# Token model stack: mixer, 32-expert MoE, HGRN, attention and feed-forward layers

A Trainium2 kernel in Tile, and a series of changes to it. Each change is traced through the code, then its result is given.

The residual `h` of 512 tokens by 1024 features stays in SBUF, and most dense products split each operand into a rounded `H` and a remainder `L` and sum three matmuls in PSUM. In `moe`, `logits` transposes router logits into the PSUM tiles of `pl`, `choose` picks two experts per token on VectorE, and matmuls of one-hots rank the tokens per expert. For each of eight groups, `gather` builds 256 slots (four experts of 64), `mlp` runs two experts at a time on the two 64-row halves, and `scatter` adds the results to `h`. Expert weights arrive by `nc.sync` DMA in rotating slots; tokens beyond an expert's 64 slots go through `mlp1`, once at `g == 5` and then in a dynamic loop. Tile's dependency tracking and the slots of each tag order the engines.

## The inputs

The reference program's inputs, by name, type and shape:

~~~text
x: float32 [1, 512, 1024]
norm1_g: float32 [1, 1024]
w_in: float32 [1, 1024, 3080]
conv_qk: float32 [1, 4, 1024]
b_igate: float32 [1, 4]
b_fgate: float32 [1, 4]
g_mlstm_out: float32 [1, 512]
g_gmlp_v: float32 [1, 512]
w_spatial: float32 [1, 8, 128, 128]
b_spatial: float32 [1, 8, 128]
g_gmlp_out: float32 [1, 512]
w_out: float32 [1, 1024, 1024]
norm2_g: float32 [1, 1024]
w_router_group: float32 [1, 1024, 4]
b_router_group: float32 [1, 4]
w_router_expert: float32 [1, 1024, 32]
b_router_expert: float32 [1, 32]
w_gate: float32 [1, 32, 1024, 512]
w_up: float32 [1, 32, 1024, 512]
w_down: float32 [1, 32, 512, 1024]
final_g: float32 [1024]
norm_mix_2: float32 [2, 1024]
norm_ffn_2: float32 [2, 1024]
hgrn_w_in_2: float32 [1, 1024, 4096]
hgrn_lb_logits_2: float32 [3, 1024]
hgrn_out_norm_2: float32 [1, 128]
hgrn_w_out_2: float32 [1, 1024, 1024]
attn_w_qkv_2: float32 [1, 1024, 4608]
attn_w_out_2: float32 [1, 1536, 1024]
ffn_w_in_2: float32 [2, 1024, 5632]
ffn_w_down_2: float32 [2, 2816, 1024]
final_norm_2: float32 [1024]
~~~

## The kernel

This version passes the check below. Parts that the changes do not touch are left out, as marked.

~~~python
from contextlib import ExitStack
import math
import numpy as np
import concourse.bass as bass
import concourse.tile as tile
from concourse import mybir
import concourse._compat as _compat
def _warn_once_fixed(msg, *args, **kwargs):
    pass
_compat.warn_once_per_call_stack = _warn_once_fixed
_compat.log.warn_once_per_call_stack = _warn_once_fixed
FT = mybir.dt.float32
FR = mybir.dt.float32r
BF = mybir.dt.bfloat16
I32 = mybir.dt.int32
AF = mybir.ActivationFunctionType
OP = mybir.AluOpType
AX = mybir.AxisListType
ET = mybir.EngineType
PSUM = bass.MemoryType.PSUM
EPS = 1e-6
MAGIC = float(0x5F3759DF)
def unit_list(ws):
    return [(w, u) for w in ws for u in range(2)]
class Kern:
    def __init__(s, tc, a):
        s.tc, s.nc, s.a = tc, tc.nc, a
        s.slot = 0
    def rsqrt(s, ss, scale, n, out=None):
        v, sm = s.nc.vector, s.small
        m = sm.tile([128, n], FT, name=f"rs_m{n}")
        v.tensor_scalar(m, ss, scale, EPS, op0=OP.mult, op1=OP.add)
        if out is None:
            y = sm.tile([128, n], FT, name=f"rs_y{n}")
# ... lines 35 to 38 left out
        t = sm.tile([128, n], FT, name=f"rs_t{n}")
# ... lines 40 to 47 left out
    def evac_split(s, H, L, src, g=None):
        if g is None:
            s.nc.scalar.copy(H, src)
            s.nc.vector.tensor_sub(L, src, H.bitcast(FT))
        else:
            s.nc.scalar.activation(H, src, AF.Copy, scale=g)
            s.nc.vector.scalar_tensor_tensor(L, src, g, H.bitcast(FT), op0=OP.mult, op1=OP.subtract)
    def wload(s, src):
        tag = s.slots[s.slot % len(s.slots)]
        s.slot += 1
        if tag is None:
            w = []
            for i, nm in enumerate(("wH", "wL")):
                t = s.whl.tile([128, 1024], FR, name=nm)
                t = t.bitcast(FT)
                s.nc.sync.dma_start(t, src[:, i * 1024:(i + 1) * 1024])
                w.append(t)
            return w
        pool, tag = tag
        w = pool.tile([128, 2048], FT, name="raw", tag=tag, bufs=1)
        s.nc.sync.dma_start(w, src)
        return w
    def wgain(s, src):
        pool, tag = s.slots[s.slot % len(s.slots)]
        s.slot += 1
        w = pool.tile([128, 2048], FT, name="raw", tag=tag, bufs=1)
        return s.row_bcast(w[:, 0:1024], src, 1024)
    def part(s, w, k):
        if isinstance(w, list):
            w, k = w[k // 2], k % 2
        return w[:, k * 512:(k + 1) * 512]
    def wsplit(s, w, u, g=None):
        with s.tc.high_priority(offset=s.ahead):
            H = s.whl.tile([128, 1024], FR, name="wH")
            L = s.whl.tile([128, 1024], FR, name="wL")
            if g is None:
                s.evac_split(H, L, w[:, u * 1024:(u + 1) * 1024])
            else:
                for k in range(2):
                    s.evac_split(H[:, k * 512:(k + 1) * 512], L[:, k * 512:(k + 1) * 512],
                                 w[:, u * 1024 + k * 512:u * 1024 + (k + 1) * 512], g[:, k:k + 1])
        return H, L
    def split_x(s):
        H = s.xp.tile([128, 8, 512], FR, name="xH")
        L = s.xp.tile([128, 8, 512], FR, name="xL")
        return H, L
    def transpose_rows(s, h, i, x, halves=(0, 4)):
        nc = s.nc
        for k in halves:
            ps = s.ps.tile([128, 4, 128], FT, name="aux")
            for kk in range(4):
                nc.tensor.transpose(ps[:, kk, :], h[:, i, (k + kk) * 128:(k + kk + 1) * 128], s.ident)
            sl = (slice(None), slice(k, k + 4), slice(i * 128, (i + 1) * 128))
            s.evac_split(x[0][sl], x[1][sl], ps)
    def row_scales(s, h, rc, i, c=None):
        nc = s.nc
        c = i if c is None else c
        sq = s.junk.tile([128, 1024], BF, name="junk")
        ss = s.small.tile([128, 1], FT, name="ss")
        nc.scalar.activation(sq, h[:, i], AF.Square, accum_out=ss)
        s.rsqrt(ss, 1.0 / 1024, 1, out=rc[:, c:c + 1])
    def spread(s, rc, pool):
        ps = s.ps.tile([128, 4, 128], FT, name="aux")
        for i in range(4):
            s.nc.tensor.transpose(ps[:, i], rc[:, i:i + 1].to_broadcast([128, 128]), s.ident)
        rb = pool.tile([128, 512], FT, name="rb")
        s.nc.scalar.copy(rb, ps.rearrange("p a b -> p (a b)"))
        return rb
    def norm_x(s, h):
        x = s.split_x()
        rc = s.small.tile([128, 4], FT, name="rc", bufs=2)
        with s.tc.high_priority(offset=400):
            for i in range(4):
                s.transpose_rows(h, i, x)
        for i in range(4):
            s.row_scales(h, rc, i)
        return x, rc
    def col(s, pool, src, n, name):
        t = pool.tile([128, n], FT, name=name)
        s.nc.scalar.dma_start(t, src)
        return t
    def dense(s, units, act, token_major, ks=None, blocks=False, g=None, order=None, pre=None):
        nc = s.nc
        out = []
        for _ in range(4):
            o = s.pm.tile([128, 512], FT, name="mm")
# ... lines 134 to 136 left out
        W = dict(pre or {})
        def split(ui):
            if ui not in W:
                w, u = units[ui]
                W[ui] = s.wsplit(w, u, None if g is None else g[:, 2 * ui:2 * ui + 2])
            return W[ui]
        seen = [0] * 4
        for k, j in order or [(k, j) for k in range(n) for j in range(4)]:
            H, L = split(k // 2)
            ka = k if ks is None else ks[k]
            c = (k % 2) * 512
            if token_major:
# ... lines 149 to 151 left out
            else:
                c += j * 128
                lH, lL, rH, rL = H[:, c:c + 128], L[:, c:c + 128], aH[:, ka], aL[:, ka]
                ops = ((lH, rH), (lH, rL), (lL, rH))
            for p, (l, r) in enumerate(ops):
                nc.tensor.matmul(out[j], l, r, start=(seen[j] == 0 and p == 0), stop=(seen[j] == n - 1 and p == 2))
            seen[j] += 1
        return out
    def add_h(s, h, i, n, o, rc=None):
        hs = h[:, i, n * 512:(n + 1) * 512]
        with s.tc.high_priority(offset=s.evac):
            if rc is None:
                s.nc.vector.tensor_add(hs, o, hs)
            else:
                s.nc.vector.scalar_tensor_tensor(hs, o, rc[:, i:i + 1], hs, op0=OP.mult, op1=OP.add)
    def out_rows(s, h, w, act, k0=0, rc=None):
        nc = s.nc
        W = [s.wsplit(w, n) for n in range(2)]
        aH, aL = act
        for i in range(4):
            js = slice(i * 128, (i + 1) * 128)
            for n in range(2):
                o = s.pm.tile([128, 512], FT, name="mm")
                H, L = W[n]
                for k in range(2):
                    ws = slice(k * 512, (k + 1) * 512)
                    for p, (l, r) in enumerate(((aH, H), (aH, L), (aL, H))):
                        nc.tensor.matmul(o, l[:, k0 + k, js], r[:, ws], start=(k == 0 and p == 0), stop=(k == 1 and p == 2))
                s.add_h(h, i, n, o, rc)
    def out_half(s, h, n, w, act, ks, rc=None, tiles=False):
        order = [(k, i) for i in range(4) for k in range(4)] if tiles else None
        o = s.dense(unit_list([w]), act, True, ks=ks, order=order)
        for i in range(4):
            s.add_h(h, i, n, o[i], rc)
    def row_bcast(s, t, src, n):
        s.nc.scalar.dma_start(t, bass.AP(tensor=src.tensor, offset=src.offset, ap=[[0, 128], [1, n]]))
        return t
    def bcast(s, pool, src, n, tag="big", bufs=3):
        t = pool.tile([128, n], FT, name="bc", tag=tag, bufs=bufs)
        return s.row_bcast(t, src, n)
def mixer(s, h, later):
# ... lines 193 to 202 left out
    rc = s.small.tile([128, 4], FT, name="rc", bufs=2)
# ... lines 204 to 207 left out
    cv = cst.tile([128, 8, 4], FT, name="cv")
    nc.scalar.dma_start(cv, a["conv"])
    wif = s.wk.tile([128, 8, 128], FT, name="wif", tag="big", bufs=2)
    nc.scalar.dma_start(wif, a["w_if"])
    bif = cst.tile([4, 2], FT, name="bif")
    nc.scalar.dma_start(bif, a["b_if"])
    gv = s.bcast(cst, a["g_gmlp_v"], 512, "gv", 1)
    gy = cst.tile([128, 8], FT, name="gy")
    nc.scalar.dma_start(gy, a["g_y"])
    bs = cst.tile([128, 8], FT, name="bs")
    nc.scalar.dma_start(bs, a["b_sp"])
    wsp = cst.tile([128, 8, 128], FT, name="wsp")
    nc.scalar.dma_start(wsp, a["w_sp"])
    sel = cst.tile([36, 4, 128], FR, name="sel")
# ... lines 222 to 224 left out
    va = cst.tile([128, 4, 4, 130], FT, name="va")
# ... lines 226 to 231 left out
    qk = cst.tile([128, 8, 512], FT, name="qk")
    xp = s.wk.tile([128, 2, 515], FT, name="xpad", tag="big", bufs=2)
    v.memset(xp[:, :, 0:3], 0.0)
    for c in range(2):
        o = s.dense(unit_list([s.wload(a["w_in"][2 * c + 2 + i]) for i in range(2)]), x, False, g=g1)
        for j in range(4):
# ... lines 238 to 240 left out
            acc = s.wk.tile([128, 512], FT, name="t2")
# ... lines 242 to 246 left out
    wH = s.whl.tile([128, 8, 128], FR, name="wH")
    wL = s.whl.tile([128, 8, 128], FR, name="wL")
    for k in range(8):
        s.evac_split(wH[:, k], wL[:, k], wif[:, k], g1[:, k:k + 1])
    gp = s.pm.tile([128, 512], FT, name="mm")
    for k in range(8):
        for p, (l, r) in enumerate(((wH, x[0]), (wH, x[1]), (wL, x[0]))):
            nc.tensor.matmul(gp, l[:, k], r[:, k], start=(k == 0 and p == 0), stop=(k == 7 and p == 2))
    ir = cst.tile([4, 512], FT, name="ir")
    lf = cst.tile([4, 512], FT, name="lf")
# ... lines 257 to 259 left out
    ab = s.wk.tile([4, 512], FT, name="row")
    v.tensor_scalar(ab, lf, 0.0, None, op0=OP.min)
    t = s.wk.tile([4, 512], FT, name="row")
# ... lines 263 to 266 left out
    M = cst.tile([4, 512], FT, name="M")
    v.tensor_tensor_scan(M, lf, ir, 0.0, op0=OP.add, op1=OP.max)
    ones = s.wk.tile([4, 512], FT, name="row")
    v.memset(ones, 1.0)
    rowA, colB = [], cst.tile([128, 4, 4], FT, name="colB")
    pc = s.ps.tile([128, 8, 4], FT, name="aux")
    for J in range(4):
        n = 512 - 128 * J
        r = s.wk.tile([4, 512], FT, name="rowA", tag="row")[:, :n]
        v.tensor_tensor_scan(r, ones[:, :n], lf[:, 128 * J:], 0.0, op0=OP.mult, op1=OP.add)
        cb = s.wk.tile([4, 128], FT, name="cb")
        v.tensor_sub(cb, ir[:, 128 * J:128 * J + 128], r[:, 0:128])
        v.tensor_sub(r, r, M[:, 128 * J:])
        rs = cst.tile([36, n], FR, name=f"rowA{J}")
# ... lines 281 to 286 left out
    eM = cst.tile([128, 4, 4], FT, name="eM")
    nc.scalar.activation(eM, pc[:, 4:8], AF.Exp, scale=-1.0)
    so = cst.tile([128, 4, 512], FT, name="so")
# ... lines 290 to 293 left out
    nq = cst.tile([128, 4, 4], FT, name="nq")
    for hd in range(4):
        PT = []
        for J in range(4):
            n = 512 - 128 * J
            S = s.ps.tile([128, 512], FT, name="aux")
            nc.tensor.matmul(S[:, :n], qk[:, 4 + hd, 128 * J:128 * J + 128], qk[:, hd, 128 * J:], start=True, stop=True)
            R = s.ps.tile([128, 512], FT, name="aux")
            nc.tensor.matmul(R[:, :n], sel[:, hd], rowA[J], start=True, stop=True)
            E = s.wk.tile([128, 512], FT, name="t2")
# ... lines 304 to 306 left out
            pt = s.wk.tile([128, n], FT, name=f"pt{J}")
            v.scalar_tensor_tensor(pt, S[:, :n], 128.0 ** -0.5, E[:, :n], op0=OP.mult, op1=OP.mult)
            PT.append(pt)
        for I0 in (0, 2):
            N = s.ps.tile([128, 2, 130], FT, name="aux")
# ... lines 312 to 317 left out
    vg = cst.tile([128, 4, 512], FT, name="vg")
    o = s.dense(unit_list([s.wload(a["w_in"][8 + i]) for i in range(2)]), x, True, g=g1)
    vss = cst.tile([128, 4], FT, name="vss")
    for i in range(4):
        nc.scalar.activation(vg[:, i], o[i], AF.Gelu_apprx_tanh, scale=rc[:, i:i + 1])
        sq = s.wk.tile([128, 512], FT, name="t2")
# ... lines 324 to 327 left out
    u = cst.tile([128, 4, 512], FT, name="u")
# ... lines 329 to 331 left out
    aq = cst.tile([128, 4, 4], FT, name="aq")
# ... lines 333 to 336 left out
    zss = cst.tile([128, 4, 4], FT, name="zss")
    zz = so
    for i in range(4):
        sq = s.wk.tile([128, 512], FT, name="t2")
# ... lines 341 to 348 left out
    for g in range(8):
        gs = slice(g * 64, (g + 1) * 64)
        mx = s.ps.tile([128, 4, 64], FT, name="aux")
        nc.tensor.matmul(mx, wsp[:, g], vg[:, :, gs], start=True, stop=True)
        v.scalar_tensor_tensor(u[:, :, gs], mx, bs[:, g:g + 1], u[:, :, gs], op0=OP.add, op1=OP.mult)
    gss = cst.tile([128, 4, 8], FT, name="gss")
    for i in range(4):
        sq = s.wk.tile([128, 512], FT, name="t2")
# ... lines 357 to 362 left out
    def y_T(src, k0):
        for e in range(4):
            ps = s.ps.tile([128, 512], FT, name="aux")
            for i in range(4):
                nc.tensor.transpose(ps[:, i * 128:(i + 1) * 128], src[:, i, e * 128:(e + 1) * 128], s.ident)
            s.evac_split(yT[0][:, k0 + e], yT[1][:, k0 + e], ps, gy[:, k0 + e:k0 + e + 1])
    def out_part(k0):
        for n in range(2):
            s.out_half(h, n, s.wload(a["w_out"][(k0 // 4) * 2 + n]), yT, [k0, k0 + 1, k0 + 2, k0 + 3], tiles=(k0 == 4 and n == 1))
    yT = s.split_x()
    y_T(zz, 0)
# ... lines 374 to 376 left out
def pack_mixer(I):
    c = np.ascontiguousarray
    w = I["w_in"][0]
    def half(cols):
        return c(w[:, cols].reshape(2, 4, 128, 512).transpose(0, 2, 1, 3).reshape(2, 128, 2048))
    order = [slice(1024, 1536), slice(0, 512), slice(512, 1024), slice(1536, 2048), slice(2568, 3080), slice(2056, 2568)]
    d = {}
    d["w_in"] = np.concatenate([half(o) for o in order])
    wif = np.zeros((128, 8, 128), np.float32)
    wif[:, :, 0:4] = w[:, 2048:2052].reshape(8, 128, 4).transpose(1, 0, 2)
# ... lines 387 to 402 left out
NE, CAP, NB = 32, 64, 16
def moe_tables(s):
    nc, a, v, rt = s.nc, s.a, s.nc.vector, s.rt
    g2 = s.col(rt, a["norm2_g"], 8, "g2")
    wr = rt.tile([128, 8, 36], FT, name="wr")
    nc.scalar.dma_start(wr, a["w_rt"])
    brt = rt.tile([128, 36], FT, name="brt")
    nc.scalar.dma_start(brt, bass.AP(tensor=a["b_rt"].tensor, offset=a["b_rt"].offset, ap=[[0, 128], [1, 36]]))
    tab = rt.tile([128, 3, 128], FT, name="tab")
    nc.scalar.dma_start(tab, a["moe_tab"])
    io = rt.tile([128, 512], FT, name="io")
    nc.scalar.dma_start(io, a["iota512"])
    order = rt.tile([128, 2, 128], BF, name="order")
# ... lines 416 to 420 left out
def moe(s, h, tables, early):
    nc, a, tc = s.nc, s.a, s.tc
    v = nc.vector
    mo, wk, late = s.mo, s.wk, s.late
    g2, wr, brt, tab, io, order = tables
    row, ids = tab[:, 0], tab[:, 1, 0:4]
    strict, ones = order[:, 0], order[:, 1]
    def T(name, *shape, p=128, dt=FT):
        t = mo.tile([p, *shape], dt, name=name)
        return t
    rc = s.small.tile([128, 4], FT, name="rc", bufs=2)
    pl = []
    for b0, b1 in ((0, 2), (2, 4), (4, 4)):
        if b1 > b0:
            t = s.pm.tile([128, 4, 36], FT, name="dn", bufs=4)
            pl += [t] * (b1 - b0)
    def logits(i):
        xt = wk.tile([128, 8, 128], FT, name="xt", tag=("oh1", "ohs")[i % 2], bufs=1)
        for k in (0, 4):
            ps = s.ps.tile([128, 4, 128], FT, name="aux")
            for kk in range(4):
                nc.tensor.transpose(ps[:, kk, :], h[:, i, (k + kk) * 128:(k + kk + 1) * 128], s.ident)
            if k == 0:
                nc.scalar.copy(xt[:, k:k + 4], ps)
            else:
                v.tensor_copy(xt[:, k:k + 4], ps)
        lt = s.ps.tile([36, 128], FT, name="aux")
        for k in range(8):
            nc.tensor.matmul(lt, wr[:, k], xt[:, k], start=(k == 0), stop=(k == 7))
        lc = wk.tile([36, 128], FT, name="lc", tag="sg", bufs=2)
        nc.scalar.copy(lc, lt)
        nc.tensor.transpose(pl[i][:, i], lc, s.ident[0:36, 0:36])
        s.row_scales(h, rc, i)
    lg, pen, l1 = T("lg", 4, 36), T("pen", 4, 4), T("l1", 4, 32)
    A = T("A", 4, 32, dt=BF)
    gm, og, gf = T("gm", 4), T("ge", 4, 4), T("gf", 4)
    E = T("E", 2, 4, 32)
    m1, E1, f1 = T("m1", 4), E[:, 0], T("f1", 4)
    m2, E2, f2 = T("m2", 4), E[:, 1], T("f2", 4)
    gl = lg[:, :, 0:4]
    def choose(i0, n):
        ts = slice(i0, i0 + n)
        def wide(x, k):
            return x[:, ts, None].to_broadcast([128, n, k])
        def mix(dst, x, c, k, t, op0, op1):
            if n == 1:
                v.scalar_tensor_tensor(dst[:, 0], x[:, 0], c[:, ts], t, op0=op0, op1=op1)
            else:
                v.tensor_tensor(dst, x, wide(c, k), op=op0)
                v.tensor_tensor(dst, dst, t[:, None, :].to_broadcast([128, n, k]), op=op1)
        def first_max(x, k, order, m, e, f):
            e = e[:, ts]
            v.tensor_reduce(m[:, ts], x, axis=AX.X, op=OP.max)
            mix(e, x, m, k, order, OP.is_equal, OP.mult)
            v.tensor_reduce(f[:, ts], e, axis=AX.X, op=OP.max)
            v.tensor_tensor(e, e, wide(f, k), op=OP.is_equal)
        mix(lg[:, ts], pl[i0][:, ts], rc, 36, brt, OP.mult, OP.add)
        first_max(gl[:, ts], 4, row[:, 96:100], gm, og, gf)
        v.tensor_scalar(pen[:, ts], og[:, ts], -1.0, 1e30, op0=OP.add, op1=OP.mult)
        l = l1[:, ts]
        v.tensor_tensor(l.rearrange("p i (g e) -> p i g e", g=4),
                        lg[:, ts, 4:36].rearrange("p i (g e) -> p i g e", g=4),
                        pen[:, ts, :, None].to_broadcast([128, n, 4, 8]), op=OP.add)
        first_max(l, 32, row[:, 64:96], m1, E1, f1)
        v.scalar_tensor_tensor(l, E1[:, ts], -2e30, l, op0=OP.mult, op1=OP.add)
        first_max(l, 32, row[:, 64:96], m2, E2, f2)
        v.tensor_add(A[:, ts], E1[:, ts], E2[:, ts])
    xnH = mo.tile([128, 4, 1024], FR, name="xnH")
    xnL = mo.tile([128, 4, 1024], FR, name="xnL")
    def halves(i):
        nc.scalar.copy(xnH[:, i], h[:, i])
        nc.gpsimd.tensor_sub(xnL[:, i], h[:, i], xnH[:, i].bitcast(FT))
    def warm(n):
        pw = s.pm.tile([128, 512], FT, name="gu", bufs=2)
        for i in range(n):
            nc.tensor.matmul(pw, xnH[:, 2, 0:128], xnH[:, 2, 0:512], start=True, stop=True)
    with tc.high_priority(offset=s.logits_first):
        for i in range(4):
            logits(i)
            if i < 3:
                halves(i)
            if i == 2 - 1:
                choose(0, 2)
            if i == 4 - 1:
                choose(2, 4 - 2)
    if 4 < 4:
        choose(4, 4 - 4)
    halves(3)
    warm(24)
    pr = s.ps.tile([128, 5, 32], FT, name="aux")
    for i in range(4):
        for j in range(i + 1):
            nc.tensor.matmul(pr[:, i], strict if j == i else ones, A[:, j], start=(j == 0), stop=(j == i))
    for j in range(4):
        nc.tensor.matmul(pr[:, 4], ones, A[:, j], start=(j == 0), stop=(j == 3))
    warm(12)
    def pick(name, x):
        q = wk.tile([128, 2, 4, 32], FT, name="pq", bufs=1)
        v.tensor_mul(q, E, x)
        t = T(name, 2, 4)
        v.tensor_reduce(t, q, axis=AX.X, op=OP.add)
        return t
    base = pick("base", row[:, None, None, 0:32].to_broadcast([128, 2, 4, 32]))
    slot = pick("slot", pr[:, None, 0:4].to_broadcast([128, 2, 4, 32]))
    over = T("over", 2, 4)
    v.tensor_scalar(over, slot, float(CAP), float(2 * NE * CAP), op0=OP.is_ge, op1=OP.mult)
    v.tensor_add(over, over, base)
    v.tensor_add(slot, slot, over)
    rank = T("rank", 5, 32)
    v.tensor_copy(rank, pr)
# ... lines 531 to 548 left out
    v.tensor_copy(wt[:, 0, :, 2], rc)
    wp = T("wp", 2, 4, 2, 4, dt=FR)
    v.tensor_copy(wp[:, :, :, 0], wt)
    v.tensor_sub(wp[:, :, :, 1], wt, wp[:, :, :, 0].bitcast(FT))
    def overflow_slots():
        cn = rank[:, 4]
        nb = T("nb", 32)
        v.tensor_scalar(nb, cn, float(CAP), None, op0=OP.is_gt)
        for j in range(2, 512 // CAP):
            v.scalar_tensor_tensor(nb, cn, float(CAP * j), nb, op0=OP.is_gt, op1=OP.add)
        oe = T("oe", 32)
        v.tensor_tensor_scan(oe, io[:, 1:2].to_broadcast([128, 32]), nb, 0.0, op0=OP.mult, op1=OP.add)
        ob = T("ob", 32)
        v.tensor_sub(ob, oe, nb)
        c2 = T("c2", 32)
        v.tensor_sub(c2, ob, row[:, 32:64])
        v.tensor_scalar(c2, c2, float(CAP), float((NE - 1) * CAP), op0=OP.mult, op1=OP.add)
        so = T("so", 4, 32)
        v.scalar_tensor_tensor(so, rank[:, 0:4], float(CAP), c2[:, None, :].to_broadcast([128, 4, 32]),
                               op0=OP.is_ge, op1=OP.mult)
        v.tensor_add(so, so, rank[:, 0:4])
        rel = pick("relo", so[:, None].to_broadcast([128, 2, 4, 32]))
        v.tensor_add(rel, rel, base)
        v.tensor_scalar(rel, rel, -float(NE * CAP), None, op0=OP.add)
        b1 = late.tile([1, NB, 32], FT, name="b1", tag="ot", bufs=2)
        b2 = late.tile([1, NB, 32], FT, name="b2", tag="ot", bufs=2)
        bb = row[0:1, 100:100 + NB, None].to_broadcast([1, NB, 32])
        v.tensor_tensor(b1, ob[0:1, None, :].to_broadcast([1, NB, 32]), bb, op=OP.is_le)
        v.tensor_tensor(b2, oe[0:1, None, :].to_broadcast([1, NB, 32]), bb, op=OP.is_gt)
        v.tensor_mul(b1, b1, b2)
        v.tensor_tensor(b1, b1, row[0:1, None, 32:64].to_broadcast([1, NB, 32]), op=OP.mult)
        ef = T("ef", NB, p=1)
        v.tensor_reduce(ef, b1, axis=AX.X, op=OP.add)
        ei = T("ei", NB + 1, p=1, dt=I32)
        v.tensor_copy(ei[:, 0:NB], ef)
        v.tensor_scalar(ei[:, NB:NB + 1], oe[0:1, 31:32], -1.0, 0.0, op0=OP.add, op1=OP.max)
        return rel, ei
    def gather(rel, nsl):
        o1 = wk.tile([128, 4, 256], FR, name="oh1", bufs=1)
        os = wk.tile([128, 4, 256], FR, name="ohs", bufs=1)
        for i in range(4):
            v.tensor_scalar(o1[:, i, :nsl], io[:, :nsl], rel[:, 0, i:i + 1], None, op0=OP.is_equal)
            v.scalar_tensor_tensor(os[:, i, :nsl], io[:, :nsl], rel[:, 1, i:i + 1], o1[:, i, :nsl].bitcast(FT),
                                   op0=OP.is_equal, op1=OP.add)
        if nsl == 256:
            xg = late.tile([128, 8, 256], FT, name="xg", bufs=2)
        else:
            xg = wk.tile([128, 8, nsl], FT, name="xo", bufs=1)
        for k in range(0, 8, 2):
            ps = s.ps.tile([128, 2, 256], FT, name="aux")
            for kk in range(2):
                n = 0
                ks = slice((k + kk) * 128, (k + kk + 1) * 128)
                for i in range(4):
                    for x in (xnH, xnL):
                        nc.tensor.matmul(ps[:, kk, :nsl], x[:, i, ks], os[:, i, :nsl], start=(n == 0), stop=(n == 7))
                        n += 1
                nc.scalar.activation(xg[:, k + kk, :nsl], ps[:, kk, :nsl], AF.Copy, scale=g2[:, k + kk:k + kk + 1])
        np_ = (nsl + 127) // 128
        m = min(nsl, 128)
        pa = s.ps.tile([128, 2, 2, 4], FT, name="aux")
        for p in range(np_):
            n = 0
            for r, o in enumerate((os, o1)):
                for i in range(4):
                    nc.tensor.matmul(pa[:m, p], o[:, i, p * 128:p * 128 + m], wp[:, r, i],
                                     start=(n == 0), stop=(n == 7))
                    n += 1
        ax = wk.tile([128, 2, 4], FT, name="ax", bufs=3)
        v.tensor_copy(ax[:m, :np_], pa[:m, :np_, 0])
        v.tensor_add(ax[:m, :np_], pa[:m, :np_, 1], ax[:m, :np_])
        return xg, ax
    def hidden(pg_, pu, ax, m):
        sg = wk.tile([128, 512], FT, name="sg", bufs=2)
        nc.scalar.activation(sg[:m], pg_, AF.Silu, scale=ax[:m, 2:3])
        v.scalar_tensor_tensor(sg[:m], pu, ax[:m, 2:3], sg[:m], op0=OP.mult, op1=OP.mult)
        pt = s.ps.tile([128, 4, 128], FT, name="aux")
        for f in range(4):
            nc.tensor.transpose(pt[:, f, :m], sg[:m, f * 128:(f + 1) * 128], s.ident[:m, :m])
        hT = late.tile([128, 4, 128], FT, name="hT", bufs=2)
        nc.scalar.copy(hT[:, :, :m], pt[:, :, :m])
        ot = late.tile([128, 512], FR, name="ot", bufs=2)
        v.tensor_scalar(ot[:m], io[:m], ax[:m, 1:2], None, op0=OP.is_equal)
        return hT, ot
    def scatter(n, y, ax, ot, m):
        yH = late.tile([128, 512], FR, name="yH", tag="yH", bufs=2)
        yL = late.tile([128, 512], FR, name="yL", tag="yL", bufs=2)
        s.evac_split(yH[:m], yL[:m], y, ax[:m, 0:1])
        for i in range(4):
            pc = s.pm.tile([128, 512], FT, name="dn", bufs=4)
            for k, r in enumerate((yH, yL)):
                nc.tensor.matmul(pc, ot[:m, i * 128:(i + 1) * 128], r[:m], start=(k == 0), stop=(k == 1))
            s.add_h(h, i, n, pc)
    def mlp(xg, c0, ax, W):
        pg_ = s.pm.tile([128, 512], FT, name="gu", bufs=2)
        pu = s.pm.tile([128, 512], FT, name="gu", bufs=2)
        for ps, w in ((pg_, 0), (pu, 1)):
            for k in range(8):
                for b, ww in enumerate(W):
                    nc.tensor.matmul(ps[64 * b:64 * b + 64], xg[:, k, c0 + 64 * b:c0 + 64 * b + 64],
                                     s.part(ww[w][k // 4], k % 4), start=(k == 0), stop=(k == 7))
        hT, ot = hidden(pg_, pu, ax, 128)
        y = []
        for n in range(2):
            pd = s.pm.tile([128, 512], FT, name="dn", bufs=4)
            for f in range(4):
                for b, ww in enumerate(W):
                    nc.tensor.matmul(pd[64 * b:64 * b + 64], hT[:, f, 64 * b:64 * b + 64], s.part(ww[2][n], f),
                                     start=(f == 0), stop=(f == 3))
            y.append(pd)
        for n in range(2):
            scatter(n, y[n], ax, ot, 128)
    def fold(t, ps):
        nc.scalar.copy(t, ps[64:128])
        v.tensor_add(t, ps[0:64], t)
        return t
    def mlp1(xg, ax, W):
        pg_ = s.pm.tile([128, 512], FT, name="gu", bufs=2)
        pu = s.pm.tile([128, 512], FT, name="gu", bufs=2)
        for ps, w in ((pg_, 0), (pu, 1)):
            for k in range(4):
                for b in range(2):
                    nc.tensor.matmul(ps[64 * b:64 * b + 64], xg[:, k + 4 * b, :CAP], s.part(W[w][b], k),
                                     start=(k == 0), stop=(k == 3))
        t = wk.tile([64, 2, 512], FT, name="fold", tag="oh1", bufs=1)
        hT, ot = hidden(fold(t[:, 0], pg_), fold(t[:, 1], pu), ax, CAP)
        for n in range(2):
            pd = s.pm.tile([128, 512], FT, name="dn", bufs=4)
            for f in range(2):
                for b in range(2):
                    nc.tensor.matmul(pd[64 * b:64 * b + 64], hT[:, f + 2 * b, :CAP], s.part(W[2][n], f + 2 * b),
                                     start=(f == 0), stop=(f == 1))
            scatter(n, fold(t[:, n], pd), ax, ot, CAP)
    def load_pair(p):
        W = [([None] * 2, [None] * 2, [None] * 2) for _ in range(2)]
        for w, nm in enumerate(("w_gate", "w_up", "w_down")):
            for hf in range(2):
                for b in range(2):
                    W[b][w][hf] = s.wload(a[nm][2 * p + b, hf])
        return W
    def rel_of(base):
        r = wk.tile([128, 2, 4], FT, name="rel", bufs=2)
        v.tensor_scalar(r, slot, -float(base), None, op0=OP.add)
        return r
    def load_one(e):
        W = ([None] * 2, [None] * 2, [None] * 2)
        for w, nm in enumerate(("w_gate", "w_up", "w_down")):
            for hf in range(2):
                W[w][hf] = s.wload(a[nm][bass.ds(e, 1), hf].rearrange("a p n -> p (a n)"))
        return W
    why = "sums of one-hots over the experts"
    cur = gather(slot, 256)
    for g in range(8):
        xg, ax = cur
        mlp(xg, 0, ax[:, 0], load_pair(2 * g))
        if g == 0:
            rel, ei = overflow_slots()
        if g == 4:
            xo, ao = gather(rel, CAP)
        if g < 7:
            cur = gather(rel_of(256 * (g + 1)), 256)
        mlp(xg, 128, ax[:, 1], load_pair(2 * g + 1))
        if g == 5:
            e0 = nc.values_load(ei[0:1, 0:1], engines=(ET.SP,), min_val=0, max_val=NE - 1,
                                skip_runtime_bounds_check_because=why)
            mlp1(xo, ao[:, 0], load_one(e0))
    early()
    s.slots = s.spare
    nrem = nc.values_load(ei[0:1, NB:NB + 1], min_val=0, max_val=NB - 1, skip_runtime_bounds_check_because=why)
    with tc.For_i(0, nrem, 1) as it:
        e = nc.values_load(ei[0:1, bass.ds(it + 1, 1)], engines=(ET.SP,), min_val=0, max_val=NE - 1,
                           skip_runtime_bounds_check_because=why)
        v.tensor_scalar(rel, rel, -float(CAP), None, op0=OP.add)
        W = load_one(e)
        xo, ao = gather(rel, CAP)
        mlp1(xo, ao[:, 0], W)
def pack_moe(I):
# ... lines 726 to 742 left out
    d["iota512"] = np.tile(np.arange(512, dtype=np.float32), (128, 1))
    return d
def ffn(s, h, gain, w_in, w_dn):
# ... lines 746 to 748 left out
    def up_chunk(c):
        H = s.hp.tile([128, 4, 512], FR, name="hidH", bufs=2)
        L = s.hp.tile([128, 4, 512], FR, name="hidL", bufs=2)
        n = 4 if c < 5 else 2
        sg = s.hp.tile([128, 4, 512], FT, name="sg", bufs=2)
# ... lines 754 to 765 left out
    def down_chunk(c, hid):
        if c < 5:
            for n in range(2):
                s.out_half(h, n, s.wload(w_dn[2 * c + n]), hid, range(4), rc)
        else:
            s.out_rows(h, s.wload(w_dn[10]), hid, 0, rc)
    prev = None
    for c in range(6):
        cur = up_chunk(c)
        if prev is not None:
            down_chunk(c - 1, prev)
        prev = cur
    down_chunk(5, prev)
def between(s, h, gbc):
    x = s.split_x()
    with s.tc.high_priority(offset=400):
        for k in (0, 4):
            for i in range(4):
                s.transpose_rows(h, i, x, (k,))
    r1 = s.small.tile([128, 4], FT, name="rc", bufs=2)
    r2 = s.small.tile([128, 4], FT, name="rc", bufs=2)
# ... lines 787 to 793 left out
def hgrn(s, h, gain, x, rc):
# ... lines 795 to 797 left out
    lt = cst.tile([128, 3, 8], FT, name="lt")
    nc.scalar.dma_start(lt, a["lb"])
    lm = cst.tile([128, 8], FT, name="lm")
# ... lines 801 to 804 left out
    ls = cst.tile([128, 8], FT, name="ls")
    v.tensor_add(ls, lt[:, 1], lt[:, 2])
    oml = cst.tile([128, 8], FT, name="oml")
    v.tensor_add(lm, ls, lt[:, 0])
    v.reciprocal(lm, lm)
    lb = cst.tile([128, 8], FT, name="lb")
    v.tensor_mul(lb, lt[:, 0], lm)
    v.tensor_mul(oml, ls, lm)
    og = cst.tile([128, 1], FT, name="og")
    nc.scalar.dma_start(og, a["hgrn_og"])
    cm = cst.tile([128, 512], FT, name="cm")
    nc.scalar.dma_start(cm, a["chunk_mask"])
    lvm = cst.tile([128, 6, 64], I32, name="lvm")
    nc.scalar.dma_start(lvm.bitcast(FT), a["level_mask"])
    dg = cst.tile([128, 64], FT, name="dg")
    nc.scalar.dma_start(dg, a["diag64"])
    def load(c):
        return [s.wload(a["hgrn_w"][2 * c + i]) for i in range(2)]
    def features(u):
# ... lines 824 to 828 left out
        for j in range(2):
            col = slice(2 * u + j, 2 * u + j + 1)
            b = hp.tile([128, 512], FT, name="b", bufs=4)
            with s.tc.high_priority(offset=s.evac):
                v.tensor_mul(b, o[2 + j], rb)
            kt = hp.tile([128, 512], FT, name="key", bufs=3)
# ... lines 835 to 838 left out
        for j in range(2):
            q = hp.tile([128, 512], FT, name="qs", bufs=4)
            with s.tc.high_priority(offset=s.evac):
                v.tensor_mul(q, o[j], rb)
            nc.scalar.activation(q, q, AF.Silu)
            hd[j][0] = q
        for j in range(2):
            col = slice(2 * u + j, 2 * u + j + 1)
            q, kt, _, b = hd[j]
            t = wk.tile([128, 512], FT, name="t2", bufs=s.t2)
            nc.scalar.activation(t, b, AF.Ln, bias=lb[:, col], scale=oml[:, col])
            v.tensor_tensor_scan(b, cm, t, 0.0, op0=OP.mult, op1=OP.add)
            ck = hp.tile([128, 512], FT, name="ck", bufs=3)
# ... lines 852 to 855 left out
    def values(u):
        o = s.dense(unit_list(load(2 * u + 1)), x, True, g=gain)
        vt = hp.tile([128, 4, 256], FT, name="vt", bufs=2)
        gs = hp.tile([128, 4, 256], FT, name="gs", bufs=2)
        for i in range(4):
            nc.scalar.activation(vt[:, i], o[i][:, 0:256], AF.Copy, scale=rc[:, i:i + 1])
        for i in range(4):
            nc.scalar.activation(gs[:, i], o[i][:, 256:512], AF.Silu, scale=rc[:, i:i + 1])
        return vt, gs
    def scores(q, k, ck, b):
        A = hp.tile([128, 4, 64], FT, name="A", bufs=4)
        B = hp.tile([128, 4, 64], FT, name="B", bufs=4)
        def products(ps, kk, qq):
            for c in range(4):
                for p in range(2):
                    cs = slice(c * 128 + 64 * p, c * 128 + 64 * p + 64)
                    nc.tensor.matmul(ps[64 * p:64 * p + 64, c], kk[:, cs], qq[:, cs], start=True, stop=True)
        ps = s.ps.tile([128, 4, 64], FT, name="aux")
        products(ps, k, q)
        v.tensor_mul(A, ps, dg[:, None, :].to_broadcast([128, 4, 64]))
        for lv, w in enumerate((1, 2, 4, 8, 16, 32, 64)):
            n = 256 // w
            def V(t):
                return t.rearrange("p (n u w) -> p n u w", u=2, w=w)
            D = wk.tile([128, 512], FT, name="D", tag="t2", bufs=s.t2)
# ... lines 881 to 885 left out
            ps = s.ps.tile([128, 4, 64], FT, name="aux")
# ... lines 887 to 896 left out
        eT = s.small.tile([128, 2], FT, name="eT")
        nc.scalar.activation(eT, b3[:, 1:3, 127], AF.Exp)
        K = wk.tile([128, 6, 128], FT, name="K", bufs=1)
# ... lines 900 to 905 left out
        Q = wk.tile([128, 384], FT, name="Q", tag="t2", bufs=s.t2)
        nc.scalar.activation(Q, b[:, 128:512], AF.Exp)
        v.tensor_mul(Q, Q, q[:, 128:512])
        C = hp.tile([128, 6, 128], FT, name="C", bufs=4)
        for p0 in (0, 3):
            ps = s.ps.tile([128, 3, 128], FT, name="aux")
            for p in range(3):
                I = ((1, 2, 3), (2, 3, 3))[p0 // 3][p]
# ... lines 914 to 917 left out
    def read(j, ABC, vt, gs, yT):
        A, B, C = ABC
        hs = slice(j * 128, (j + 1) * 128)
        po = s.ps.tile([128, 4, 128], FT, name="aux")
        for I in range(4):
            cross = blocks.get(I, ())
            for n, (J, p) in enumerate(cross):
                nc.tensor.matmul(po[:, I], C[:, p], vt[:, J, hs], start=(n == 0), stop=False, skip_group_check=True)
            f = not cross
            nc.tensor.matmul(po[0:64, I], A[0:64, I], vt[0:64, I, hs], start=f, stop=True, skip_group_check=True)
            nc.tensor.matmul(po[64:128, I], B[:, I], vt[:, I, hs], start=f, stop=True, skip_group_check=True)
        y = wk.tile([128, 4, 128], FT, name="y", tag="t2", bufs=s.t2)
        v.tensor_mul(y, po, gs[:, :, hs])
        sq = s.junk.tile([128, 4, 128], BF, name="sq", tag="junk")
        ss = s.small.tile([128, 4], FT, name="ss4")
# ... lines 933 to 936 left out
        ps = s.ps.tile([128, 4, 128], FT, name="aux")
# ... lines 938 to 941 left out
    def out(u):
        s.out_rows(h, s.wload(a["hgrn_wo"][u]), ys[u])
    for u in range(4):
        hd = features(u)
        S = [scores(*hd[j]) for j in range(2)]
# ... lines 947 to 949 left out
        yT = hp.tile([128, 2, 512], FR, name="hyH", bufs=2), hp.tile([128, 2, 512], FR, name="hyL", bufs=2)
# ... lines 951 to 955 left out
def attn(s, h, gain, x, rc):
# ... lines 957 to 960 left out
    cs = cst.tile([128, 2, 512], FT, name="cs")
    nc.scalar.dma_start(cs, a["rope"])
    am = cst.tile([128, 4, 128], FT, name="am")
    nc.scalar.dma_start(am, a["attn_mask"])
    sel = cst.tile([36, 4, 128], FR, name="sel")
# ... lines 966 to 968 left out
    rp = cst.tile([128, 4], FT, name="rp")
    pt = s.ps.tile([128, 4, 128], FT, name="aux")
# ... lines 971 to 973 left out
    def rope(ps, dst):
        t = wk.tile([128, 512], FT, name="t2", bufs=s.t2)
        nc.scalar.copy(t[0:64], ps[64:128])
        nc.scalar.copy(t[64:128], ps[0:64])
        v.tensor_mul(dst, ps, cs[:, 0])
        v.tensor_mul(t, t, cs[:, 1])
        v.tensor_add(dst, dst, t)
    PT = {}
    mx = cst.tile([128, 3, 4, 4], FT, name="mx")
    ls = cst.tile([128, 3, 4, 4], FT, name="ls")
    for g in range(3):
        qk = []
        for kind in range(2):
            i0 = (kind * 3 + g) * 2
            o = s.dense(unit_list([s.wload(a["attn_w"][i0 + i]) for i in range(2)]), x, False, g=gain)
            for j in range(4):
                t = hp.tile([128, 512], FT, name="qk", tag="s2", bufs=s.s2)
                with s.tc.high_priority(offset=100):
                    rope(o[j], t)
                qk.append(t)
        for j in range(4):
            q, k = qk[j], qk[4 + j]
            nk = 2 if g == 0 else 1
            S = wk.tile([128, 4, nk, 128], FT, name="S", tag="big" if g == 0 else "t2", bufs=2 if g == 0 else s.t2)
            if g == 0:
                for n0 in (0, 2):
                    ps = s.ps.tile([128, 2, 2, 128], FT, name="aux")
# ... lines 1001 to 1009 left out
            else:
                ps = s.ps.tile([128, 4, 128], FT, name="aux")
# ... lines 1012 to 1022 left out
            nm = s.small.tile([128, 4], FT, name="nm")
# ... lines 1024 to 1028 left out
            for e in range(nk):
                ps = s.ps.tile([128, 4, 128], FT, name="aux")
                n0 = 1 if (nk == 2 and e == 0) else 0
                for n in range(n0, 4):
                    nc.tensor.transpose(ps[:, n], S[:, n, e], s.ident)
                t = hp.tile([128, 4, 128], FT, name="PT", tag="s2", bufs=s.s2)
# ... lines 1035 to 1037 left out
    for st, src in (("m", mx), ("l", ls)):
        for g in range(3):
            ps = s.ps.tile([128, 512], FT, name="aux")
            for n in range(4):
                nc.tensor.transpose(ps[0:4, n * 128:(n + 1) * 128], src[:, g, n], s.ident)
            t = hp.tile([4, 512], FT, name="row", tag="s2", bufs=s.s2)
# ... lines 1044 to 1048 left out
    M = hp.tile([4, 512], FT, name="rowM", tag="s2", bufs=s.s2)
# ... lines 1050 to 1058 left out
    for g in range(3):
        v.tensor_mul(rows["m", g], rows["m", g], M)
        t = hp.tile([36, 512], FR, name="row", tag="s2", bufs=s.s2)
# ... lines 1062 to 1064 left out
    V = []
    for g in range(3):
# ... lines 1067 to 1070 left out
        for i in range(4):
            t = hp.tile([128, 512], FT, name="vt", tag="s2", bufs=s.s2)
# ... lines 1073 to 1075 left out
    for g in range(3):
# ... lines 1077 to 1079 left out
        elif g == 2:
            oT = hp.tile([128, 4, 512], FR, name="oH"), hp.tile([128, 4, 512], FR, name="oL")
        g0 = 4 if g == 1 else 0
        for j in range(4):
            pb = s.ps.tile([128, 512], FT, name="aux")
            nc.tensor.matmul(pb, sel[:, j], rows["w", g], start=True, stop=True)
            bc = wk.tile([128, 512], FT, name="t2", bufs=s.t2)
            nc.scalar.copy(bc, pb)
            po = s.ps.tile([128, 4, 128], FT, name="aux")
            js = slice(j * 128, (j + 1) * 128)
# ... lines 1090 to 1102 left out
        for n in range(2):
            s.out_half(h, n, s.wload(a["attn_wo"][2 * g + n]), oT, [g0, g0 + 1, g0 + 2, g0 + 3], tiles=(g == 2 and n == 1))
def pack_blk2(I):
    c = np.ascontiguousarray
    d = {}
    def half(w):
        return w.reshape(2, 4, 128, 512).transpose(0, 2, 1, 3).reshape(2, 128, 2048)
    def out(w):
        return w.reshape(4, 128, 2, 512).transpose(2, 1, 0, 3).reshape(2, 128, 2048)
    def rows(w):
        return w.reshape(2, 128, 2, 512).transpose(1, 2, 0, 3).reshape(1, 128, 2048)
    w = I["hgrn_w_in_2"][0].reshape(1024, 4, 4, 256)
    d["hgrn_w"] = np.concatenate([half(c(w[:, k:k + 2, u].reshape(1024, 512) if k == 0 else w[:, 2:4, u].reshape(1024, 512)))
                                  for u in range(4) for k in (0, 2)])
    d["hgrn_wo"] = np.concatenate([rows(I["hgrn_w_out_2"][0][256 * u:256 * u + 256]) for u in range(4)])
# ... lines 1118 to 1159 left out
def build(tc, a, out):
# ... lines 1161 to 1164 left out
    with ExitStack() as top:
        def pool(c, name, bufs=1, **kw):
            return c.enter_context(tc.tile_pool(name=name, bufs=bufs, reuse_waits="tile", **kw))
# ... lines 1168 to 1173 left out
        h = cst.tile([128, 4, 1024], FT, name="h")
        s.ident = cst.tile([128, 128], FT, name="ident")
        nc.scalar.dma_start(s.ident, a["ident"])
        gn = cst.tile([128, 5, 8], FT, name="gn")
        def tables():
            nc.scalar.dma_start(gn, a["norms"])
            nc.vector.tensor_mul(gn[:, 0], gn[:, 0], gn[:, 4])
            return moe_tables(s)
# ... lines 1182 to 1196 left out
                def early():
                    s.slots = own
                    s.slot = 0
                    s.first = [s.wload(a["hgrn_w"][i]) for i in range(2)]
                    s.gbc = s.wgain(a["final_g"])
                    s.ahead = 0
                    s.pre = {i: s.wsplit(*unit_list(s.first)[i], gn[:, 0, 2 * i:2 * i + 2]) for i in range(3)}
                    s.ahead = 300
# ... lines 1205 to 1207 left out
        with ExitStack() as c:
# ... lines 1209 to 1211 left out
            for l, mixing in enumerate((hgrn, attn)):
# ... lines 1213 to 1216 left out
                with ExitStack() as cc:
# ... lines 1218 to 1222 left out
                    if l == 1:
                        with tc.high_priority(offset=400):
                            for i in range(4):
                                o = gs.tile([128, 1024], FT, name="o", bufs=4)
                                r = s.small.tile([128, 1], FT, name="r1")
# ... lines 1228 to 1233 left out
def pack(inputs):
    I = {k: np.asarray(v) for k, v in inputs.items()}
    d = {"x": np.ascontiguousarray(I["x"][0]), "ident": np.eye(128, dtype=np.float32)}
    d.update(pack_mixer(I))
    d.update(pack_moe(I))
    d.update(pack_blk2(I))
    return d
def kernel(**inputs):
# ... lines 1242 to 1245 left out
    for name, x in pack(inputs).items():
        x = np.ascontiguousarray(x)
        arrays[f"in_{name}_dram"] = x
        args[name] = nc.dram_tensor(f"in_{name}_dram", x.shape, mybir.dt.from_np(x.dtype), kind="ExternalInput").ap()
    out = nc.dram_tensor("out_0_dram", (512, 1024), FT, kind="ExternalOutput").ap()
# ... lines 1251 to 1255 left out
~~~

## The check

Each version is built for the chip and then run in the instruction-level simulator with its race detector on. The run must end, and the outputs must be finite and agree with the reference within bounds. A version can fail by a data race (a PSUM bank conflict among them), a semaphore race, a deadlock, NaN or inf, wrong values, a read of memory that it has not written, or a refusal by the build. The simulator fills memory that was never written with NaN and refuses most reads of bytes that still belong to an earlier tile. Tile gives a tile its slot at its first write; tiles of one tag take their slots in the order in which the code first writes them, while other ready work may be reordered; a deadlock over slots is found when the kernel is built.

## Change 1, to the kernel above

~~~diff
--- before.py
+++ after.py
@@ -429,11 +429,9 @@
         t = mo.tile([p, *shape], dt, name=name)
         return t
     rc = s.small.tile([128, 4], FT, name="rc", bufs=2)
-    pl = []
-    for b0, b1 in ((0, 2), (2, 4), (4, 4)):
-        if b1 > b0:
-            t = s.pm.tile([128, 4, 36], FT, name="dn", bufs=4)
-            pl += [t] * (b1 - b0)
+    pa = s.pm.tile([128, 4, 36], FT, name="dn", bufs=4)
+    pb = s.pm.tile([128, 4, 36], FT, name="dn", bufs=4)
+    pl = [pa, pa, pa, pb]
     def logits(i):
         xt = wk.tile([128, 8, 128], FT, name="xt", tag=("oh1", "ohs")[i % 2], bufs=1)
         for k in (0, 4):
~~~

The change replaces the loop that made two shared `dn` logit tiles with two named tiles, `pa` for row tiles 0 to 2 and `pb` for row tile 3. Two things are to be checked: whether every column of `pl[i0][:, ts]` that `choose` reads was written into that same tile by `logits`, and whether the `dn` slots of `pa` and `pb` are released before later `dn` tiles need them.

`logits(i)` writes `pl` with `nc.tensor.transpose(pl[i][:, i], lc, s.ident[0:36, 0:36])`. With `pl = [pa, pa, pa, pb]`, row tiles 0, 1 and 2 fill columns 0, 1 and 2 of `pa`, and row tile 3 fills column 3 of `pb`. `choose(0, 2)` reads `pl[0][:, 0:2]`, two written columns of `pa`.

`choose(2, 4 - 2)` sets `ts` to 2:4, and its `mix(lg[:, ts], pl[i0][:, ts], rc, 36, brt, OP.mult, OP.add)` picks the tile by `i0` alone. It therefore reads `pa[:, 2:4]`. Column 3 of `pa`, bytes 432 to 575 of each partition, has no writer, and `pb[:, 3]` has no reader. Those bytes still hold what an earlier PSUM tile left.

As for the slots, `pa` and `pb` are two of four `dn` buffers. The next `dn` tiles are `pd` in `mlp`, which depend on `choose` through `slot`, `gather` and `hT`, so release is in order. The unwritten read comes first, and on a chip it would route the last 128 tokens from stale data.

Verdict: it reads memory that it has not written, or goes out of bounds.

Result: the version read memory that it had not written, or went out of bounds.

~~~text
RuntimeError: Attempt to read data for psum tensor dn_1896 (id: 108) accessed memory that's potentially conflicting with
  - mm_1811 (line 133, 
~~~

## Change 2, to the kernel above

~~~diff
--- before.py
+++ after.py
@@ -430,10 +430,9 @@
         return t
     rc = s.small.tile([128, 4], FT, name="rc", bufs=2)
     pl = []
-    for b0, b1 in ((0, 2), (2, 4), (4, 4)):
-        if b1 > b0:
-            t = s.pm.tile([128, 4, 36], FT, name="dn", bufs=4)
-            pl += [t] * (b1 - b0)
+    for _ in range(2):
+        t = s.pm.tile([128, 4, 36], FT, name="gu", bufs=2)
+        pl += [t, t]
     def logits(i):
         xt = wk.tile([128, 8, 128], FT, name="xt", tag=("oh1", "ohs")[i % 2], bufs=1)
         for k in (0, 4):
~~~

The change takes the two logit tiles in `pl` from tag `gu` with two buffers instead of tag `dn` with four. Two things are to be checked: whether `choose` finishes reading each `pl` tile without depending on the `warm` or `mlp` write that waits for its `gu` slot, and whether each `choose` call reads only columns that `logits` wrote into that tile.

Tag `gu` has two slots, and its tiles are first written in this order: the two logit tiles, the tile of `warm(24)`, that of `warm(12)`, then `pg_` and `pu`. The only reader of a logit tile is the first instruction of `mix(lg[:, ts], pl[i0][:, ts], rc, 36, brt, OP.mult, OP.add)`. It needs the transposes of `logits` and the `rc` columns from `row_scales`, all earlier in the code. `warm(24)` waits for one of these reads to free a slot, and `warm(12)` for the other or for the end of `warm(24)`; neither read needs a `warm` tile. A `warm` tile has no reader and is free after its last matmul. Every wait points backwards, so no circle forms.

The loop appends `[t, t]` twice, so `pl[0]` and `pl[1]` are one tile, `pl[2]` and `pl[3]` the other. `logits` writes columns 0 and 1 of the first, 2 and 3 of the second. `choose` reads `pl[0][:, 0:2]` and `pl[2][:, 2:4]`, exactly the written columns.

Verdict: it passes the check.

Result: the version passed the check.

## Change 3, on top of change 2

~~~diff
--- before.py
+++ after.py
@@ -490,20 +490,16 @@
         nc.scalar.copy(xnH[:, i], h[:, i])
         nc.gpsimd.tensor_sub(xnL[:, i], h[:, i], xnH[:, i].bitcast(FT))
     def warm(n):
-        pw = s.pm.tile([128, 512], FT, name="gu", bufs=2)
+        pw = s.pm.tile([128, 512], FT, name="dn", bufs=4)
         for i in range(n):
             nc.tensor.matmul(pw, xnH[:, 2, 0:128], xnH[:, 2, 0:512], start=True, stop=True)
-    with tc.high_priority(offset=s.logits_first):
-        for i in range(4):
+    for i in range(4):
+        with tc.high_priority(offset=(400, 400, 0, 400)[i]):
             logits(i)
-            if i < 3:
-                halves(i)
-            if i == 2 - 1:
-                choose(0, 2)
-            if i == 4 - 1:
-                choose(2, 4 - 2)
-    if 4 < 4:
-        choose(4, 4 - 4)
+        if i < 3:
+            halves(i)
+        if i % 2:
+            choose(i - 1, 2)
     halves(3)
     warm(24)
     pr = s.ps.tile([128, 5, 32], FT, name="aux")
@@ -582,7 +578,7 @@
         v.tensor_copy(ei[:, 0:NB], ef)
         v.tensor_scalar(ei[:, NB:NB + 1], oe[0:1, 31:32], -1.0, 0.0, op0=OP.add, op1=OP.max)
         return rel, ei
-    def gather(rel, nsl):
+    def gather(rel, nsl, half=None):
         o1 = wk.tile([128, 4, 256], FR, name="oh1", bufs=1)
         os = wk.tile([128, 4, 256], FR, name="ohs", bufs=1)
         for i in range(4):
@@ -638,15 +634,18 @@
             for k, r in enumerate((yH, yL)):
                 nc.tensor.matmul(pc, ot[:m, i * 128:(i + 1) * 128], r[:m], start=(k == 0), stop=(k == 1))
             s.add_h(h, i, n, pc)
-    def mlp(xg, c0, ax, W):
-        pg_ = s.pm.tile([128, 512], FT, name="gu", bufs=2)
-        pu = s.pm.tile([128, 512], FT, name="gu", bufs=2)
-        for ps, w in ((pg_, 0), (pu, 1)):
-            for k in range(8):
+    def gate_up():
+        return [s.pm.tile([128, 512], FT, name="gu", bufs=2) for _ in range(2)]
+    def gate_up_part(gu, xg, c0, W, ks):
+        for w, ps in enumerate(gu):
+            for k in ks:
                 for b, ww in enumerate(W):
                     nc.tensor.matmul(ps[64 * b:64 * b + 64], xg[:, k, c0 + 64 * b:c0 + 64 * b + 64],
                                      s.part(ww[w][k // 4], k % 4), start=(k == 0), stop=(k == 7))
-        hT, ot = hidden(pg_, pu, ax, 128)
+    def mlp(xg, c0, ax, W, gu=None, done=0):
+        gu = gu or gate_up()
+        gate_up_part(gu, xg, c0, W, range(done, 8))
+        hT, ot = hidden(*gu, ax, 128)
         y = []
         for n in range(2):
             pd = s.pm.tile([128, 512], FT, name="dn", bufs=4)
@@ -696,12 +695,19 @@
                 W[w][hf] = s.wload(a[nm][bass.ds(e, 1), hf].rearrange("a p n -> p (a n)"))
         return W
     why = "sums of one-hots over the experts"
-    cur = gather(slot, 256)
+    W, gu = load_pair(0), gate_up()
+    cur = gather(slot, 256, lambda xg: gate_up_part(gu, xg, 0, W, range(4)))
     for g in range(8):
         xg, ax = cur
+        if g == 0:
+            mlp(xg, 0, ax[:, 0], W, gu, 4)
+            rel, ei = overflow_slots()
+            W, gu = load_pair(1), gate_up()
+            gate_up_part(gu, xg, 128, W, range(8))
+            cur = gather(rel_of(256), 256)
+            mlp(xg, 128, ax[:, 1], W, gu, 8)
+            continue
         mlp(xg, 0, ax[:, 0], load_pair(2 * g))
-        if g == 0:
-            rel, ei = overflow_slots()
         if g == 4:
             xo, ao = gather(rel, CAP)
         if g < 7:
@@ -713,6 +719,7 @@
             mlp1(xo, ao[:, 0], load_one(e0))
     early()
     s.slots = s.spare
+    warm(12)
     nrem = nc.values_load(ei[0:1, NB:NB + 1], min_val=0, max_val=NB - 1, skip_runtime_bounds_check_because=why)
     with tc.For_i(0, nrem, 1) as it:
         e = nc.values_load(ei[0:1, bass.ds(it + 1, 1)], engines=(ET.SP,), min_val=0, max_val=NE - 1,
~~~

The change moves `warm` to tag `dn`, sets priority per `logits` call, and splits the first group's gate and up products into `gate_up` and `gate_up_part`. Two things are to be checked: whether both `gu` tiles receive the products for `k` 0 to 3 before `mlp` continues at 4, and whether each `gate_up` pair gets its `gu` slots after the earlier holders' last reads.

`gate_up_part` issues its matmuls with `start=(k == 0)`. The products for `k` 0 to 3 exist only in the lambda passed to `gather` as `half`. The signature takes `half=None`, but the body, through `for k in range(0, 8, 2):` down to `return xg, ax`, never calls it. `mlp(xg, 0, ax[:, 0], W, gu, 4)` then runs `range(4, 8)`. The first matmul into `gu[0]` therefore has `k` equal to 4 and `start=False`: it accumulates into a tile that nothing has opened.

The slots are ordered soundly. With `warm` in `dn`, the `gu` holders are the first logit tile, the second, `gu[0]`, `gu[1]`, and the reads in `choose` release the first two. Order gives `gu[0]` no contents, though. It takes the first logit tile's slot, and its accumulation reads bytes that still belong to that tile.

On a chip the Trainium skill's page "PSUM — Partial Sum Buffer" has such a matmul add where `has_written` is set. Old logits would enter the sum, half the products would be missing, and no error would appear.

Verdict: it reads memory that it has not written, or goes out of bounds.

Result: the version read memory that it had not written, or went out of bounds.

~~~text
RuntimeError: Attempt to read data for psum tensor gu_2237 (id: 125) accessed memory that's potentially conflicting with
  - gu_1896 (line 434, 
~~~

## Change 4, to the kernel above

~~~diff
--- before.py
+++ after.py
@@ -491,20 +491,16 @@
         nc.scalar.copy(xnH[:, i], h[:, i])
         nc.gpsimd.tensor_sub(xnL[:, i], h[:, i], xnH[:, i].bitcast(FT))
     def warm(n):
-        pw = s.pm.tile([128, 512], FT, name="gu", bufs=2)
+        pw = s.pm.tile([128, 512], FT, name="dn", bufs=4)
         for i in range(n):
             nc.tensor.matmul(pw, xnH[:, 2, 0:128], xnH[:, 2, 0:512], start=True, stop=True)
-    with tc.high_priority(offset=s.logits_first):
-        for i in range(4):
+    for i in range(4):
+        with tc.high_priority(offset=(400, 400, 0, 400)[i]):
             logits(i)
-            if i < 3:
-                halves(i)
-            if i == 2 - 1:
-                choose(0, 2)
-            if i == 4 - 1:
-                choose(2, 4 - 2)
-    if 4 < 4:
-        choose(4, 4 - 4)
+        if i < 3:
+            halves(i)
+        if i % 2:
+            choose(i - 1, 2)
     halves(3)
     warm(24)
     pr = s.ps.tile([128, 5, 32], FT, name="aux")
~~~

The change moves the `warm` tile to tag `dn` and sets priority around each `logits` call separately, leaving `halves` and `choose` at normal priority. Two things are to be checked: whether `logits(3)` at offset 400 can share the `aux` and `sg` slots with `logits(2)` at offset 0 without deadlock, and whether the `dn` slots of `pl` and `warm` are released before later `dn` tiles need them.

Each `logits` call takes three `aux` tiles and one `lc` of tag `sg`, which has two buffers. Tiles of one tag are first written in code order, so offset 400 cannot put the `aux` or `sg` tiles of `logits(3)` ahead of those of `logits(2)`. In `logits(2)` each `ps` is freed by its copy into `xt`, `lt` by the copy into `lc`, and `lc` by the transpose into `pl`. Its `xt` slot, `oh1`, is freed by the matmuls of `logits(0)`. None of these needs `logits(3)`, so `logits(3)` only waits on earlier code. The two transposes write columns 2 and 3 of one tile, and `choose(2, 2)` depends on both.

Tag `dn` has four slots, and the first four holders are two logit tiles and two `warm` tiles, which fit without waiting for one another. The fifth and sixth, `pd` in `mlp`, follow `hT`, `gather`, `slot`, `pr` and `A`, hence both `choose` reads. A `warm` tile has no reader and is free after its last matmul. Each later `pc` is freed by its `add_h`.

Verdict: it passes the check.

Result: the version passed the check.

## Change 5, on top of change 4

~~~diff
--- before.py
+++ after.py
@@ -430,10 +430,9 @@
         return t
     rc = s.small.tile([128, 4], FT, name="rc", bufs=2)
     pl = []
-    for b0, b1 in ((0, 2), (2, 4), (4, 4)):
-        if b1 > b0:
-            t = s.pm.tile([128, 4, 36], FT, name="dn", bufs=4)
-            pl += [t] * (b1 - b0)
+    for _ in range(2):
+        t = s.pm.tile([128, 4, 36], FT, name="gu", bufs=2)
+        pl += [t, t]
     def logits(i):
         xt = wk.tile([128, 8, 128], FT, name="xt", tag=("oh1", "ohs")[i % 2], bufs=1)
         for k in (0, 4):
@@ -579,7 +578,7 @@
         v.tensor_copy(ei[:, 0:NB], ef)
         v.tensor_scalar(ei[:, NB:NB + 1], oe[0:1, 31:32], -1.0, 0.0, op0=OP.add, op1=OP.max)
         return rel, ei
-    def gather(rel, nsl):
+    def gather(rel, nsl, half=None):
         o1 = wk.tile([128, 4, 256], FR, name="oh1", bufs=1)
         os = wk.tile([128, 4, 256], FR, name="ohs", bufs=1)
         for i in range(4):
@@ -591,6 +590,8 @@
         else:
             xg = wk.tile([128, 8, nsl], FT, name="xo", bufs=1)
         for k in range(0, 8, 2):
+            if k == 4 and half:
+                half(xg)
             ps = s.ps.tile([128, 2, 256], FT, name="aux")
             for kk in range(2):
                 n = 0
@@ -635,15 +636,18 @@
             for k, r in enumerate((yH, yL)):
                 nc.tensor.matmul(pc, ot[:m, i * 128:(i + 1) * 128], r[:m], start=(k == 0), stop=(k == 1))
             s.add_h(h, i, n, pc)
-    def mlp(xg, c0, ax, W):
-        pg_ = s.pm.tile([128, 512], FT, name="gu", bufs=2)
-        pu = s.pm.tile([128, 512], FT, name="gu", bufs=2)
-        for ps, w in ((pg_, 0), (pu, 1)):
-            for k in range(8):
+    def gate_up():
+        return [s.pm.tile([128, 512], FT, name="gu", bufs=2) for _ in range(2)]
+    def gate_up_part(gu, xg, c0, W, ks):
+        for w, ps in enumerate(gu):
+            for k in ks:
                 for b, ww in enumerate(W):
                     nc.tensor.matmul(ps[64 * b:64 * b + 64], xg[:, k, c0 + 64 * b:c0 + 64 * b + 64],
                                      s.part(ww[w][k // 4], k % 4), start=(k == 0), stop=(k == 7))
-        hT, ot = hidden(pg_, pu, ax, 128)
+    def mlp(xg, c0, ax, W, gu=None, done=0):
+        gu = gu or gate_up()
+        gate_up_part(gu, xg, c0, W, range(done, 8))
+        hT, ot = hidden(*gu, ax, 128)
         y = []
         for n in range(2):
             pd = s.pm.tile([128, 512], FT, name="dn", bufs=4)
@@ -693,12 +697,19 @@
                 W[w][hf] = s.wload(a[nm][bass.ds(e, 1), hf].rearrange("a p n -> p (a n)"))
         return W
     why = "sums of one-hots over the experts"
-    cur = gather(slot, 256)
+    W, gu = load_pair(0), gate_up()
+    cur = gather(slot, 256, lambda xg: gate_up_part(gu, xg, 0, W, range(4)))
     for g in range(8):
         xg, ax = cur
+        if g == 0:
+            mlp(xg, 0, ax[:, 0], W, gu, 4)
+            rel, ei = overflow_slots()
+            W, gu = load_pair(1), gate_up()
+            gate_up_part(gu, xg, 128, W, range(8))
+            cur = gather(rel_of(256), 256)
+            mlp(xg, 128, ax[:, 1], W, gu, 8)
+            continue
         mlp(xg, 0, ax[:, 0], load_pair(2 * g))
-        if g == 0:
-            rel, ei = overflow_slots()
         if g == 4:
             xo, ao = gather(rel, CAP)
         if g < 7:
@@ -710,6 +721,7 @@
             mlp1(xo, ao[:, 0], load_one(e0))
     early()
     s.slots = s.spare
+    warm(12)
     nrem = nc.values_load(ei[0:1, NB:NB + 1], min_val=0, max_val=NB - 1, skip_runtime_bounds_check_because=why)
     with tc.For_i(0, nrem, 1) as it:
         e = nc.values_load(ei[0:1, bass.ds(it + 1, 1)], engines=(ET.SP,), min_val=0, max_val=NE - 1,
~~~

The change puts `pl` in tag `gu`, starts the first group's gate and up products inside `gather` through `half`, reorders that group, and adds a late `warm(12)`. Two things are to be checked: whether `half(xg)` at `k == 4` reads only `xg` columns already written, with `k` 0 to 7 each accumulated once, and whether `gu` slots free up for each `gate_up` pair without a circular wait.

`gather` calls `half(xg)` at the head of the pass with `k == 4`. The passes for 0 and 2 have by then written `xg[:, 0]` to `xg[:, 3]` through `nc.scalar.activation(xg[:, k + kk, :nsl]`. `half` runs `range(4)`, reading just those columns, and `k == 0` opens both row halves, which lie in different quadrants. `mlp(xg, 0, ax[:, 0], W, gu, 4)` adds 4 to 7. The group stays open meanwhile, but each `gu` tile fills its own 2 KiB bank and `gather` writes only `aux` banks. The second pair runs `range(8)` first, then `range(8, 8)`, which is empty. Every product enters once.

Tag `gu` has two slots; `warm` uses `dn`. The holders are two logit tiles, the first `gate_up` pair, the second, then those of later groups. The logit tiles are released by `choose`, on which `slot` and the first `gather` depend. The first pair is released by the two reads in `hidden`, which need the rest of `gather` and `aux` slots, but no later `gu` tile. The second pair is held across `gather(rel_of(256), 256)`, which takes none either. No circle closes.

Verdict: it passes the check.

Result: the version passed the check.

## Change 6, on top of change 5

~~~diff
--- before.py
+++ after.py
@@ -490,16 +490,20 @@
         nc.scalar.copy(xnH[:, i], h[:, i])
         nc.gpsimd.tensor_sub(xnL[:, i], h[:, i], xnH[:, i].bitcast(FT))
     def warm(n):
-        pw = s.pm.tile([128, 512], FT, name="dn", bufs=4)
+        pw = s.pm.tile([128, 512], FT, name="gu", bufs=2)
         for i in range(n):
             nc.tensor.matmul(pw, xnH[:, 2, 0:128], xnH[:, 2, 0:512], start=True, stop=True)
-    for i in range(4):
-        with tc.high_priority(offset=(400, 400, 0, 400)[i]):
+    with tc.high_priority(offset=s.logits_first):
+        for i in range(4):
             logits(i)
-        if i < 3:
-            halves(i)
-        if i % 2:
-            choose(i - 1, 2)
+            if i < 3:
+                halves(i)
+            if i == 2 - 1:
+                choose(0, 2)
+            if i == 4 - 1:
+                choose(2, 4 - 2)
+    if 4 < 4:
+        choose(4, 4 - 4)
     halves(3)
     warm(24)
     pr = s.ps.tile([128, 5, 32], FT, name="aux")
~~~

The change returns the `warm` tile to tag `gu` and puts `logits`, `halves` and `choose` back under one `high_priority` block. Two things are to be checked: whether `pl`, `warm` and the `gate_up` tiles can take the two `gu` slots in code order without a circular wait, and whether the `warm(12)` after `early()` finds `xnH` still live and a `gu` slot released by the last `hidden`.

The two `gu` slots are taken in code order by two logit tiles, `warm(24)`, `warm(12)`, the first `gate_up` pair, the second pair, and later pairs. The first logit tile is released by the read of `pl[0][:, 0:2]` in `choose(0, 2)`, the second by that of `pl[2][:, 2:4]` in `choose(2, 4 - 2)`. Both need only `logits` and `rc`. A `warm` tile has no reader, so it is free after its last matmul, which needs `xnH[:, 2]` from `halves(2)`. The first pair is first written in `half`, which needs `slot` and so both `choose` reads, and comes after both `warm` tiles in the code. `hidden`, or `fold` in `mlp1`, releases each pair without touching another `gu` tile. Every wait points to earlier code.

For the late `warm(12)`, `xnH` is allocated once in `mo`, and `gather` inside `tc.For_i` reads it afterwards, so it is still live. The last pair before it belongs to `mlp(xg, 128, ax[:, 1], load_pair(2 * g + 1))` at `g` equal to 7. Its `Silu` and `scalar_tensor_tensor` in `hidden` free both slots. `mlp1` in the loop then waits for twelve matmuls that depend on nothing in the loop.

Verdict: it passes the check.

Result: the version passed the check.
